# A change to a kernel

A Trainium2 kernel in raw Bass. Each change is traced through the code before it is run; then its result is given, and at the end why.

## The inputs

From the reference program:

~~~python
D_MODEL = 1024
BATCH = 1
SEQ = 256
DEPTH = 2
DEC_BATCH = 8
DEC_SEQ = 8
PAST_LEN = 2048
PAGE_SIZE = 128
BRANCH_WIDTH = D_MODEL // 2
N_BRANCH = 3
LRU_WIDTH = BRANCH_WIDTH
LRU_BLOCKS = 8
LRU_BLOCK = LRU_WIDTH // LRU_BLOCKS
CONV_WIDTH = 4
LRU_C = 8.0
MLA_HEADS = 8
QK_NOPE = 64
QK_ROPE = 32
QK_HEAD = QK_NOPE + QK_ROPE
V_HEAD = BRANCH_WIDTH // MLA_HEADS
Q_LORA = D_MODEL // 4
KV_LORA = D_MODEL // 4
ROPE_THETA = 10000.0
Q_BLOCK = 128
ATTN_SCALE = QK_HEAD ** -0.5
CHUNK = 128
SGU_WIDTH = BRANCH_WIDTH
SGU_GROUPS = 4
SGU_GROUP_DIM = SGU_WIDTH // SGU_GROUPS
D_FF = ((8 * D_MODEL + 3 * 256 - 1) // (3 * 256)) * 256
EPS = 1e-6
NEG_INF = -1e30
OFF_CQ = LRU_WIDTH
OFF_CKV = OFF_CQ + Q_LORA
OFF_KPE = OFF_CKV + KV_LORA
OFF_U = OFF_KPE + QK_ROPE
OFF_V = OFF_U + SGU_WIDTH
OFF_G = OFF_V + SGU_WIDTH
IN_WIDTH = OFF_G + N_BRANCH * D_MODEL
kernel_name = 'hybrid_rglru_mla_chunkmlp_decode_step'
~~~

The reference program's inputs, by name, type and shape:

~~~text
x_prompt: float32 [1, 256, 1024]
x_sample: float32 [8, 8, 1024]
cache_kv_latent: float32 [2, 160, 128, 256]
cache_k_rope: float32 [2, 160, 128, 32]
page_table: int32 [8, 16]
state_rglru_h: float32 [2, 8, 512]
state_rglru_conv: float32 [2, 8, 3, 512]
attn_norm: float32 [2, 1024]
w_in: float32 [2, 1024, 5152]
conv_w: float32 [2, 4, 512]
conv_b: float32 [2, 512]
lru_gate_a_w: float32 [2, 8, 64, 64]
lru_gate_a_b: float32 [2, 8, 64]
lru_gate_x_w: float32 [2, 8, 64, 64]
lru_gate_x_b: float32 [2, 8, 64]
lru_lambda: float32 [2, 512]
q_a_norm: float32 [2, 256]
w_uq: float32 [2, 256, 768]
kv_a_norm: float32 [2, 256]
w_ukv: float32 [2, 256, 1024]
q_nope_norm: float32 [2, 64]
q_rope_norm: float32 [2, 32]
k_nope_norm: float32 [2, 64]
k_rope_norm: float32 [2, 32]
sgu_ln_g: float32 [2, 512]
sgu_ln_b: float32 [2, 512]
sgu_w: float32 [2, 4, 128, 128]
sgu_b: float32 [2, 4, 128]
w_branch: float32 [2, 3, 512, 1024]
w_out: float32 [2, 1024, 1024]
ffn_norm: float32 [2, 1024]
w_gate: float32 [2, 1024, 2816]
w_up: float32 [2, 1024, 2816]
w_down: float32 [2, 2816, 1024]
~~~

## The kernel

This version passes the check below. Parts that the changes do not touch are left out, as marked.

~~~python
from contextlib import ExitStack
import numpy as np
import concourse.bass as bass
from concourse import mybir
DEPTH, D, SEQ, NB, NT = 2, 1024, 256, 8, 8
TS = NB * NT
T = SEQ + TS
KT = D // 128
H, DN, DR, DV = 8, 64, 32, 64
HT = H * NT
KVL = 256
PAGE, NPG, PAST, NPHYS = 128, 16, 2048, 160
NF = 2816 // 128
UNIT = 1024
SLOTS = 3
N_A, N_D, N_E, N_F, N_G = 19, 36, 8, 2 * NF, NF
UNITS = N_A + N_D + N_E + N_F + N_G
U_D, U_E, U_F, U_G = N_A, N_A + N_D, N_A + N_D + N_E, N_A + N_D + N_E + N_F
assert UNITS % SLOTS == 0
EPS = 1e-6
SCALE = float((DN + DR) ** -0.5)
GELU_C = float(np.sqrt(2.0 / np.pi))
ROW = KVL + 2
CHUNK = 2
NCH = NPG // CHUNK
TBUF = 4
MASKED = -1e30
RROWS, RRAW, PHALF = 4, 8, 8
ROUND = 18
MERGE = (0, 2, 1)
def _columns(parts):
    at, n = {}, 0
    for name, width in parts:
        at[name] = (n, n + width)
        n += width
    return at, n
VEC, NVEC = _columns((("attn_g", 8), ("ffn_g", 8), ("conv_w", 16), ("conv_b", 4), ("ba", 4), ("bx", 4),
                      ("lam", 4), ("qa_g", 2), ("kva_g", 2), ("qn_g", 1), ("kn_g", 1), ("qr_g", 1),
# ... lines 39 to 45 stand in the diff
    ctx = ExitStack()
    def sb(name, shape, dt=f32, on=None):
        return (on or ctx).enter_context(nc.sbuf_tensor(name, shape, dt))
    x = sb("x", [128, KT, T])
    h_hi, h_lo = sb("h_hi", [128, KT, T], f32r), sb("h_lo", [128, KT, T], f32r)
    raw = sb("raw", [128, SLOTS, UNIT])
    w_hi, w_lo = sb("w_hi", [128, SLOTS, UNIT], f32r), sb("w_lo", [128, SLOTS, UNIT], f32r)
    const = sb("const", [128, NCONST])
    ones = sb("ones", [128, 128])
    vec = sb("vec", [128, NVEC])
    rb = sb("rb", [128, T])
    small = sb("small", [128, 48])
    hlast = sb("hlast", [128, 4, 1 + NB])
    convn = sb("convn", [128, 4, 1 + NB, 3])
    table = sb("table", [1, NB * NPG], i32)
    y0_hi, y0_lo = sb("y0_hi", [128, 4, T], f32r), sb("y0_lo", [128, 4, T], f32r)
    under_y2 = ExitStack()
    v_tokens = sb("v_tokens", [128, 3, 4 * 128], on=under_y2)
    under_y2.close()
    y2_hi, y2_lo = sb("y2_hi", [128, 4, T], f32r), sb("y2_lo", [128, 4, T], f32r)
    st1 = ExitStack()
    va = sb("va", [128, 4, T], on=st1)
    ua = sb("ua", [128, 4, T], on=st1)
    xpp = sb("xpp", [128, 4, 3 + SEQ], on=st1)
# ... lines 70 to 75 left out
    y1_hi, y1_lo = sb("y1_hi", [128, 4, T], f32r), sb("y1_lo", [128, 4, T], f32r)
# ... lines 77 to 83 left out
    wv = sb("wv", [128, 2, H * DV], on=st)
    st2 = ExitStack()
    before_scores = ExitStack()
    ksq = sb("ksq", [128, 4, T], on=before_scores)
    before_scores.close()
    sp_ = sb("sp_", [128, 3, 384], on=st2)
    pst = sb("pst", [128, 3, 8], on=st2)
    beside_scores = sb("beside_scores", [128, 4 * T - 3 * 384 - 24], on=st2)
    kpe = sb("kpe", [128, T], on=st2)
    lat = sb("lat", [128, 2, T], on=st2)
    lat_hi, lat_lo = sb("lat_hi", [128, 2, T], f32r, on=st2), sb("lat_lo", [128, 2, T], f32r, on=st2)
    qn = sb("qn", [128, 4, T], on=st2)
    qpe = sb("qpe", [128, 2, T], on=st2)
    st3 = ExitStack()
    tmp8 = sb("tmp8", [128, KT, T], on=st3)
    cq = sb("cq", [128, 2, T], on=st3)
    cq_hi, cq_lo = sb("cq_hi", [128, 2, T], f32r, on=st3), sb("cq_lo", [128, 2, T], f32r, on=st3)
    rt = sb("rt", [128, 2, T], on=st3)
    wgate = sb("wgate", [128, 2, 4, 128], on=st3)
    ge = sb("ge", [128, 4, T], on=st3)
    wsp = sb("wsp", [128, 4, 128], on=st3)
    wss = sb("wss", [TS, 4, TS], on=st3)
    sbias = sb("sbias", [128, 4, T], on=st3)
    wk_raw = sb("wk_raw", [128, 2, 2, 256], on=st3)
    wkT = sb("wkT", [128, 4, 256], on=st3)
    qpz = sb("qpz", [128, H, T], on=st3)
    st3.close()
    st3 = ExitStack()
    under_keys = sb("under_keys", [128, 4, T], on=st3)
    kT = sb("kT", [128, 4, T], on=st3)
    qz = sb("qz", [128, H, T], on=st3)
    vp = sb("vp", [128, 2, H * DV], on=st3)
    pT = sb("pT", [128, 2, 384], on=st3)
    st3.close()
    st2.close()
    st4 = ExitStack()
    olatT = sb("olatT", [128, 2, H, TS], on=st4)
    olat = sb("olat", [128, KVL + 2], on=st4)
    m1 = sb("m1", [128, HT], on=st4)
    snp = sb("snp", [TS, HT], on=st4)
    mx = sb("mx", [HT, 1 + HT + 2], on=st4)
    linv = sb("linv", [128, 2], on=st4)
    beside_kpe = sb("beside_kpe", [128, 121], on=st4)
    under_merge = ExitStack()
    th = sb("th", [128, 12, T], on=under_merge)
    acc = sb("acc", [128, 4, T], on=under_merge)
    under_merge.close()
    tpage = sb("tpage", [128, TBUF, CHUNK, 384], on=st4)
    lt_hi = sb("lt_hi", [128, 2, CHUNK, 384], f32r, on=st4)
    ksqp = sb("ksqp", [128, 2, 512], on=st4)
    sraw = sb("sraw", [128, 2, NPG, HT], on=st4)
    kss = sb("kss", [128, 2, NPG, H], on=st4)
    mxh = sb("mxh", [128, NPG // 2, HT], on=st4)
    prob = sb("prob", [128, NPG, HT], on=st4)
    p_hl = sb("p_hl", [128, PHALF, 2 * HT], f32r, on=st4)
    rrow = sb("rrow", [128, RRAW, KVL], on=st4)
    beside_rows = sb("beside_rows", [128, 768], on=st4)
    lt_lo = sb("lt_lo", [128, 2, CHUNK, 256], f32r, on=st4)
    r_hi, r_lo = sb("r_hi", [128, RROWS, ROW], f32r, on=st4), sb("r_lo", [128, RROWS, KVL], f32r, on=st4)
    st4.close()
# ... lines 144 to 151 left out
    PS = ctx.enter_context(nc.psum_tensor("PS", [128, 8, 512], f32))
# ... lines 153 to 167 left out
        def at(self, l, n):
            return l * self.per_layer + (n + self.credit)
# ... lines 170 to 180 left out
    bank_free = [Signal(f"bank_free{b}", BANK_USES[b], credit=1) for b in range(8)]
# ... lines 182 to 215 left out
    gth = Signal("gelu_tanh", 2)
    gelu = Signal("gelu_ready", 2)
# ... lines 218 to 228 left out
    sgu_y = Signal("sgu_gated", 1)
    y2h = Signal("y2_hi_ready", 1)
    y2_ready = Signal("y2_ready", 1)
# ... lines 232 to 238 left out
    wk_ready = Signal("wk_split", 1)
# ... lines 240 to 256 left out
    ps_mm = Signal("prompt_scores", H)
    ps_max = Signal("prompt_max", H)
    ps_exp = Signal("prompt_exp", H)
    ps_prob = Signal("prompt_prob", H)
    ps_tr = Signal("prompt_prob_transposed", H)
    ps_pT = Signal("prompt_probT", H)
    ps_pv = Signal("prompt_pv", H)
    y1h = Signal("y1_hi_prompt", 4)
    y1p = Signal("y1_prompt", 4)
# ... lines 266 to 340 left out
    def _(sp):
        sp.dma_start(raw[:, 0, :], ins["stream"][0]).then_inc(raw_in[0].sem, 16)
        for i in range(2):
            sp.dma_start(x[:, 4 * i:4 * i + 4, :], ins["xT"][:, 4 * i:4 * i + 4, :]).then_inc(x_moved[i].sem, 16)
        for s in range(1, SLOTS):
            sp.dma_start(raw[:, s, :], ins["stream"][s]).then_inc(raw_in[s].sem, 16)
        sp.dma_start(const[:], ins["consts"]).then_inc(consts_in.sem, 16)
        sp.dma_start(table[:], ins["page_table"]).then_inc(consts_in.sem, 16)
        def stream(l, first, groups):
            with sp.Fori(0, groups) as g:
                for s in range(SLOTS):
                    sp.wait_ge(lo_done.sem, l * UNITS + (g * SLOTS + (first * SLOTS + s + 1)))
                    sp.dma_start(raw[:, s, :], ins["stream"][bass.ds(l * UNITS + (g * SLOTS + (first * SLOTS + s + SLOTS)), 1)].rearrange(
# ... lines 354 to 358 left out
        def load_tpages(l, b, c, of):
            at = of[CHUNK * c:CHUNK * c + CHUNK]
            if not (isinstance(b, int) and b == 0 and c < TBUF):
                sp.wait_ge(pt_lo.sem, pt_lo.at(l, b * NCH + (c + 1 - TBUF)))
                sp.wait_ge(pt_rope.sem, pt_rope.at(l, b * NCH + (c + 1 - TBUF)))
            for i in range(CHUNK):
                sp.dma_start(tpage[:, c % TBUF, i, :],
                             ins["tcache"][bass.ds(l * NPHYS + at[i], 1)].rearrange("o p n -> p (o n)")
                             ).then_inc(tpage_in[c % TBUF].sem, 16)
        def load_rows(l, q, m, of):
            at = of[2 * m:2 * m + 2]
            if not (isinstance(q, int) and q == 0 and m < 4):
                sp.wait_ge(rows_split.sem, rows_split.at(l, q * (NPG // 2) + (m - 3)))
            for i in range(2):
                sp.dma_start(rrow[:, (2 * m + i) % RRAW, :],
                             ins["rcache"][bass.ds(l * NPHYS + at[i], 1)].rearrange("o p n -> p (o n)")
                             ).then_inc(rows_in[m % 4].sem, 16)
        def sequence(l, b):
            of = pages_at(b)
            for c in range(NCH):
                load_tpages(l, b, c, of)
                if c == 0:
                    if not (isinstance(b, int) and b < 3):
                        load_rows(l, b - 3, 7, pages_at(b - 3))
                    if not (isinstance(b, int) and b < 2):
                        older = pages_at(b - 2)
                elif not (isinstance(b, int) and b < 2):
                    load_rows(l, b - 2, c - 1, older)
        def weights(l, u):
            sp.wait_ge(lo_done.sem, l * UNITS + (u - SLOTS + 1))
            sp.dma_start(raw[:, u % SLOTS, :], ins["stream"][bass.ds(l * UNITS + u, 1)].rearrange(
                "o p n -> p (o n)")).then_inc(raw_in[u % SLOTS].sem, 16)
        def layer(l, groups):
            stream(l, 0, 6)
            weights(l, U_D + 2)
            sp.wait_ge(latnew_ready.sem, latnew_ready.at(l, 1))
            sp.wait_ge(qn_ready.sem, qn_ready.at(l, 1))
            sp.wait_ge(sgu_y.sem, sgu_y.at(l, 1))
            of = pages_at(0)
            for c in range(NCH):
                load_tpages(l, 0, c, of)
            sequence(l, 1)
            sp.wait_ge(p_free.sem, p_free.at(l, 1))
            sequence(l, 2)
            weights(l, U_D + 3)
            weights(l, U_D + 4)
            with sp.Fori(0, (NB - 4) // 2) as i:
                sequence(l, 2 * i + 3)
                sequence(l, 2 * i + 4)
            sequence(l, NB - 1)
            q, u = NB - 2, U_D + 5
            load_rows(l, q - 1, 7, pages_at(q - 1))
            of, last = pages_at(q), pages_at(q + 1)
            for m in range(5):
                load_rows(l, q, m, of)
            weights(l, u)
            load_rows(l, q, 5, of)
            weights(l, u + 1)
            weights(l, u + 2)
            load_rows(l, q, 6, of)
            load_rows(l, q, 7, of)
            weights(l, u + 3)
            load_rows(l, q + 1, 0, last)
            load_rows(l, q + 1, 1, last)
            weights(l, u + 4)
            load_rows(l, q + 1, 2, last)
            load_rows(l, q + 1, 3, last)
# ... lines 426 to 434 left out
        sp.wait_ge(consts_in.sem, 32)
        with sp.Fori(0, DEPTH - 1) as l:
            layer(l, UNITS // SLOTS - 7)
        layer(DEPTH - 1, UNITS // SLOTS - 8)
        sp.wait_ge(x_ready.sem, (DEPTH * 2 + 1) * KT)
        sp.dma_start(outs["yT"], x[:]).then_inc(x_moved[0].sem, 16)
        sp.wait_ge(x_moved[0].sem, 32)
        sp.wait_ge(out_sent.sem, DEPTH * out_sent.per_layer)
    @block.gpsimd
    def _(pool):
        nc.gpsimd.memset(ones[:], 1.0).then_inc(consts_set.sem, 1)
        with pool.Fori(0, DEPTH) as l:
# ... lines 447 to 465 left out
            def gelu_argument(n, src):
                pool.wait_ge(gsq.sem, gsq.at(l, n + 1))
                pool.sem_inc(waits_passed, 1)
                nc.gpsimd.tensor_scalar(ge[:], ge[:], 0.044715, 1.0, ALU.mult, ALU.add)
                pool.drain()
                nc.gpsimd.tensor_tensor(ge[:], ge[:], src[:], ALU.mult).then_inc(garg.sem, 1)
            gelu_argument(0, va)
# ... lines 473 to 478 left out
            nc.gpsimd.tensor_tensor(comb_lo[:, :, :, 32:288], wk_raw[:], f(comb_hi[:, :, :, 32:288]), ALU.subtract).then_inc(wk_ready.sem, 1)
# ... lines 480 to 502 left out
            gelu_argument(1, ua)
            pool.wait_ge(vln.sem, vln.at(l, 1))
            pool.sem_inc(waits_passed, 1)
            pool.dma_start(outs["vrows"][bass.ds(l, 1)].rearrange("o p k t -> p (o k) t"), va[:, :, SEQ:T]).then_inc(out_sent.sem, 16)
            pool.wait_ge(sn_copied.sem, sn_copied.at(l, 1))
            pool.sem_inc(waits_passed, 1)
            pat = [[8, NB], [0, H], [1, NT]]
# ... lines 510 to 512 left out
            nc.gpsimd.affine_select(out=snew[:], in_=snew[:], compare_op=ALU.is_ge, fill=MASKED, base=0,
                                                pattern=[[-8, NB], [0, H], [0, NT]], channel_multiplier=1).then_inc(sn_ready.sem, 1)
# ... lines 515 to 567 left out
            pool.wait_ge(y1p.sem, y1p.at(l, 4))
# ... lines 569 to 585 left out
    def _(pe):
# ... lines 587 to 620 left out
        def project(l):
# ... lines 622 to 666 left out
            pe.wait_ge(gelu.sem, gelu.at(l, 1))
            grouped(PS[:, 1, 0:T], ones[:], [va[:, j, :] for j in range(4)]).then_inc(mean_mm.sem, 1)
# ... lines 669 to 677 left out
            grouped(PS[:, 6, 0:T], ones[:], [ge[:, j, :] for j in range(4)]).then_inc(var_mm.sem, 1)
            pe.wait_ge(wk_ready.sem, wk_ready.at(l, 1))
# ... lines 680 to 691 left out
            for k, b in ((0, 6), (1, 3)):
                pe.wait_ge(bank_free[b].sem, banks.take(l, b))
                for j in range(4):
                    last = mm(PS[:, b, 128 * j:128 * j + 128], wkT[:, j, 128 * k:128 * k + 128],
                              qz[:, 2 * j:2 * j + 2, SEQ:T], start=True, stop=True)
# ... lines 697 to 701 left out
        def spatial_and_attention_inputs(l):
            def v_transposed(c, b):
# ... lines 704 to 706 left out
                for g in range(4):
                    last = nc.tensor.transpose(PS[0:n, b, 128 * g:128 * g + 128], va[:, g, 128 * c:128 * c + n], cst("ident"))
# ... lines 709 to 716 left out
            for hh in range(4):
                last = mm(PS[:, 6, 128 * hh:128 * hh + 128], cst("sel")[:, 128 * hh:128 * hh + 128],
                          qpe[:, :, SEQ:T], start=True, stop=True)
# ... lines 720 to 722 left out
            for k in range(2):
                last = nc.tensor.transpose(PS[0:TS, 7, 128 * k:128 * k + 128], lat[:, k, SEQ:T], cst("ident"))
# ... lines 725 to 736 left out
            pe.wait_ge(bank_free[2].sem, banks.take(l, 2))
            pe.wait_ge(qpz_ready.sem, qpz_ready.at(l, 1))
            mm(PS[0:TS, 2, :], kpe[:, SEQ:T], qpz[:, :, SEQ:T], start=True, stop=False)
            for j in range(4):
                last = mm(PS[0:TS, 2, 128 * j:128 * j + 128], kT[:, j, SEQ:T], qz[:, 2 * j:2 * j + 2, SEQ:T],
                          start=False, stop=j == 3)
            last.then_inc(sn_mm.sem, 1)
        def spatial(l):
            pe.wait_ge(sgu_w.sem, sgu_w.at(l, 1))
            for g in range(4):
                pe.wait_ge(bank_free[4 + g].sem, banks.take(l, 4 + g))
                for c in range(2):
                    pe.wait_ge(vT.sem, vT.at(l, c + 1))
                    mm(PS[:, 4 + g, 128 * c:128 * c + 128], v_tokens[:, c, 128 * g:128 * g + 128], wsp[:, g, :], start=True, stop=True)
                pe.wait_ge(vT.sem, vT.at(l, 3))
                mm(PS[:, 4 + g, SEQ:T], v_tokens[0:TS, 2, 128 * g:128 * g + 128], wss[:, g, :], start=True, stop=True).then_inc(sgu_mm.sem, 1)
        def prompt_attention(l):
            def scores(h):
                b = h % 2
                pe.wait_ge(bank_free[b].sem, banks.take(l, b))
                for qt, c0, n in ((0, 0, 128), (1, 128, 256)):
                    t = slice(128 * qt, 128 * qt + 128)
                    mm(PS[:, b, c0:c0 + n], qz[:, h, t], kT[:, h // 2, 0:n], start=True, stop=False)
# ... lines 760 to 766 stand in the diff
                o = PS[64 * (h % 2):64 * (h % 2) + 64, ob, :]
                mm(o[:, 0:256], vp[:, 0, 64 * h:64 * h + 64], pT[:, h % 2, 0:256], start=True, stop=False)
                mm(o[:, 128:256], vp[:, 1, 64 * h:64 * h + 64], pT[:, h % 2, 256:384], start=False, stop=True).then_inc(ps_pv.sem, 1)
            scores(0)
            scores(1)
            spatial(l)
            pe.wait_ge(vp_ready.sem, vp_ready.at(l, 2))
            for h in range(H):
                if h + 2 < H:
                    scores(h + 2)
                b = 2 + h % 2
                pe.wait_ge(ps_prob.sem, ps_prob.at(l, h + 1))
                pe.wait_ge(bank_free[b].sem, banks.take(l, b))
                for i in range(3):
                    last = nc.tensor.transpose(PS[:, b, 128 * i:128 * i + 128], sp_[:, h % 3, 128 * i:128 * i + 128], cst("ident"))
                last.then_inc(ps_tr.sem, 1)
                if h:
                    values(h - 1)
            values(H - 1)
        def rotary_bank(p, par):
            return 4 + par if p < NPG // 2 else 6
        def keys(l, b, p, par):
            s, t, i = p % 2, p // CHUNK % 2, p % CHUNK
# ... lines 790 to 890 left out
        def pages_end_and_first_round(l):
# ... lines 892 to 927 left out
            pe.wait_ge(y2_ready.sem, y2_ready.at(l, 1))
# ... lines 929 to 938 left out
        y_tiles = [(y0_hi, y0_lo), (y1_hi, y1_lo), (y2_hi, y2_lo)]
# ... lines 940 to 1003 left out
        assert banks.base == BANK_USES, banks.base
    @block.scalar
    def _(act):
        def A(out, in_, func, **kw):
            return nc.scalar.activation(out, in_, func, **kw)
        def release(b):
            act.drain().then_inc(bank_free[b].sem, 1)
        def split(l, c, i=0, step=0):
# ... lines 1012 to 1014 left out
            A(w_hi[:, s, :], raw[:, s, :], ACT.Copy).then_inc(hi_done.sem, 1)
# ... lines 1016 to 1019 left out
        def norm(l, n, tmp):
# ... lines 1021 to 1027 left out
            release(4)
            if n == 0:
                split(l, 1)
            for j in range(4):
                act.wait_ge(ht_ready.sem, ht_ready.at(l, 4 * n + j + 1))
                A(h_hi[:, 2 * j:2 * j + 2, :], tmp[:, 2 * j:2 * j + 2, :], ACT.Copy).then_inc(hh_ready.sem, 1)
# ... lines 1034 to 1036 left out
        def evac(l, u, bank, dst, sq):
            act.wait_ge(unit_done.sem, unit_done.at(l, u + 1))
            A(dst, PS[:, bank, 0:T], ACT.Copy)
# ... lines 1040 to 1042 left out
            release(bank)
# ... lines 1044 to 1047 left out
        def conv_rows(l, u, bank):
            j = u - 2
            act.wait_ge(unit_done.sem, unit_done.at(l, u + 1))
            A(xpp[:, j, 3:], PS[:, bank, 0:SEQ], ACT.Copy)
            A(xps[:, j, :, 3:], PS[:, bank, SEQ:T].rearrange("p (b t) -> p b t", b=NB), ACT.Copy)
            act.drain().then_inc(a_copied.sem, 1)
            release(bank)
        def project(l):
# ... lines 1056 to 1064 left out
            release(5)
# ... lines 1066 to 1070 left out
            A(cq_hi[:], cq[:], ACT.Copy).then_inc(chi.sem, 1)
# ... lines 1072 to 1080 left out
            evac(l, 9, 1, va[:, 0, :], None)
# ... lines 1082 to 1084 left out
            release(6)
            release(7)
# ... lines 1087 to 1089 left out
            evac(l, 10, 2, va[:, 1, :], None)
            act.wait_ge(cscaled.sem, cscaled.at(l, 2))
            A(lat_hi[:], lat[:], ACT.Copy).then_inc(chi.sem, 1)
            split(l, 13)
            evac(l, 11, 3, va[:, 2, :], None)
            split(l, 14)
            evac(l, 12, 0, va[:, 3, :], None)
            A(ge[:], va[:], ACT.Square).then_inc(gsq.sem, 1)
            act.wait_ge(params.sem, params.at(l, 1))
            for j in range(4):
                for g, dst, hb in ((0, tr, S_HBA), (1, ti, S_HBX)):
# ... lines 1101 to 1103 left out
                    release(b)
            split(l, 15)
            for m, bank in ((0, 1), (1, 2), (2, 3), (3, 0)):
# ... lines 1107 to 1110 left out
                A(qn[:, m, :], PS[:, bank, 0:T], ACT.Copy)
                A(tmp8[:, 4 + m, :], PS[:, bank, 0:T], ACT.Square)
                act.drain().then_inc(uq_copied.sem, 1)
                release(bank)
            split(l, 16)
            for m, bank in ((0, 1), (1, 2)):
# ... lines 1117 to 1120 left out
                A(qpe[:, m, :], PS[:, bank, 0:T], ACT.Copy)
                A(tmp8[:, m, :], PS[:, bank, 0:T], ACT.Square)
                act.drain().then_inc(uq_copied.sem, 1)
                release(bank)
            act.wait_ge(garg.sem, garg.at(l, 1))
            A(ge[:], ge[:], ACT.Tanh, scale=GELU_C).then_inc(gth.sem, 1)
# ... lines 1127 to 1132 left out
            evac(l, 15, 3, ua[:, 0, :], None)
            act.wait_ge(qstat.sem, qstat.at(l, 1))
            log_mean(tmp8[:, 4:8, :], PS[:, 4:8, 0:T], DN)
            for b in range(4, 8):
                release(b)
            act.wait_ge(lru_gated.sem, lru_gated.at(l, 1))
            act.wait_ge(lru_clamped.sem, lru_clamped.at(l, 1))
            act.wait_ge(gelu.sem, gelu.at(l, 1))
            A(ge[:], mu[:], ACT.Ln, bias=ones[:, 0:1])
# ... lines 1142 to 1144 left out
            evac(l, 16, 0, ua[:, 1, :], None)
# ... lines 1146 to 1149 left out
            A(ge[:], va[:], ACT.Square).then_inc(varsq.sem, 1)
            evac(l, 17, 2, ua[:, 2, :], None)
            act.wait_ge(qstat.sem, qstat.at(l, 2))
            log_mean(tmp8[:, 0:2, :], PS[:, 4:6, 0:T], DR)
            release(4)
            release(5)
            act.wait_ge(var_mm.sem, var_mm.at(l, 1))
            log_mean(rb[:], PS[:, 6, 0:T], 512, scale=0.25)
            release(6)
            root(tmp8[:, 0:2, :]).then_inc(qrs.sem, 1)
            root(rb[:]).then_inc(sgu_rs.sem, 1)
            evac(l, 18, 3, ua[:, 3, :], None)
        def spatial_and_attention_inputs(l):
            act.wait_ge(lru_h.sem, lru_h.at(l, 1))
            A(y0_hi[:], ti[:], ACT.Copy).then_inc(y0h.sem, 1)
            act.wait_ge(qn_ready.sem, qn_ready.at(l, 1))
            for j, b in enumerate((0, 1, 2, 7)):
                act.wait_ge(kT_mm.sem, kT_mm.at(l, j + 1))
                A(kT[:, j, :], PS[:, b, 0:T], ACT.Copy)
                A(ksq[:, j, :], PS[:, b, 0:T], ACT.Square)
                act.drain().then_inc(kT_copied.sem, 1)
                release(b)
            A(ge[:], ua[:], ACT.Square).then_inc(gsq.sem, 1)
            def v_copied(c, b):
                n = 128 if c < 2 else TS
                act.wait_ge(vT_mm.sem, vT_mm.at(l, c + 1))
                A(v_tokens[0:n, c, :], PS[0:n, b, :], ACT.Copy).then_inc(vT.sem, 1)
                release(b)
            act.wait_ge(sgu_scaled.sem, sgu_scaled.at(l, 1))
            for j in range(4):
                last = A(va[:, j, :], va[:, j, :], ACT.Identity, scale=sm(S_HLN, j), bias=v("ln_b", j))
# ... lines 1181 to 1183 left out
            for b in range(4):
                release(b)
# ... lines 1186 to 1189 left out
            act.wait_ge(y0_ready.sem, y0_ready.at(l, 1))
            act.wait_ge(sel_mm.sem, sel_mm.at(l, 1))
            for jt in range(2):
                last = A(q128[:, :, 32 * jt:32 * jt + 32].rearrange("p b (h t) -> p h b t", h=4),
                         PS[:, 6, :].rearrange("p (h j b t) -> p h j b t", h=4, j=2, b=NB)[:, :, jt], ACT.Copy)
            last.then_inc(q128_hi.sem, 1)
            act.wait_ge(latT_mm.sem, latT_mm.at(l, 1))
            A(latnew[:, 0:KVL], PS[0:TS, 7, 0:KVL], ACT.Copy)
            A(latnew[:, KVL:], ones[0:TS, 0:2], ACT.Copy)
            release(7)
            for c in range(2):
                act.wait_ge(vp_mm.sem, vp_mm.at(l, c + 1))
                A(vp[:, c, :], PS[:, c, :], ACT.Copy).then_inc(vp_ready.sem, 1)
                release(c)
            act.drain().then_inc(latnew_ready.sem, 1)
            act.wait_ge(garg.sem, garg.at(l, 2))
            A(ge[:], ge[:], ACT.Tanh, scale=GELU_C).then_inc(gth.sem, 1)
        def prompt_attention(l):
            def exps(h):
                s, cols = h % 3, pst[:, h % 3, :]
                act.wait_ge(ps_max.sem, ps_max.at(l, h + 1))
                A(sp_[:, s, 0:128], sp_[:, s, 0:128], ACT.Exp, scale=SCALE, bias=cols[:, 2:3], accum_out=cols[:, 4:5])
                A(sp_[:, s, 128:384], sp_[:, s, 128:384], ACT.Exp, scale=SCALE, bias=cols[:, 3:4], accum_out=cols[:, 5:6])
# ... lines 1213 to 1228 stand in the diff
                act.wait_ge(ps_tr.sem, ps_tr.at(l, h + 1))
                if h >= 2:
# ... lines 1231 to 1238 stand in the diff
            A(lt_hi[:, c % 2], tpage[:, c % TBUF], ACT.Copy).then_inc(pt_hi.sem, 1)
        def seq_log(l, b, par):
            act.wait_ge(pk_ss.sem, pk_ss.at(l, b * NPG + NPG))
            A(kss[:, par], kss[:, par], ACT.Ln, scale=1.0 / DN, bias=eps_t)
        def seq_rs(l, b, par):
            act.drain()
            A(kss[:, par], kss[:, par], ACT.Exp, scale=-0.5).then_inc(s_rs.sem, 1)
        def page_rows_hi(l, q, m):
            act.wait_ge(rows_in[m % 4].sem, rows_in[m % 4].at(l, rows_pair(q, m)))
            if not (isinstance(q, int) and q == 0 and m < 2):
                act.wait_ge(pv_mm.sem, pv_mm.at(l, q * NPG + (2 * m - 2)))
            at, src = slice(2 * (m % 2), 2 * (m % 2) + 2), slice(2 * (m % 4), 2 * (m % 4) + 2)
            A(r_hi[:, at, 0:KVL], rrow[:, src, :], ACT.Copy).then_inc(rows_hi.sem, 1)
        def seq_exp(l, b, par):
            act.wait_ge(s_sub.sem, s_sub.at(l, b + 1))
            if not (isinstance(b, int) and b == 0):
                act.wait_ge(p_split.sem, p_split.at(l, b * 4))
            A(prob[:], nope(par), ACT.Exp, scale=SCALE)
            A(snp[:], snp[:], ACT.Exp, scale=SCALE).then_inc(s_exp.sem, 1)
        def sequence(l, b, par, tail=True, last=False):
            q0 = 0 if par else 288
            if not (isinstance(b, int) and b < 2):
                act.wait_ge(s_exp.sem, s_exp.at(l, b - 1))
            for p in range(NPG):
# ... lines 1263 to 1272 left out
                A(sraw[:, par, p, :].rearrange("p (g c) -> p g c", g=2), PS[:, 2 * s:2 * s + 2, q0:q0 + 32], ACT.Copy).then_inc(pk_s.sem, 1)
# ... lines 1274 to 1293 left out
        def gate(l, r, j):
# ... lines 1295 to 1298 left out
            release(j % 4)
        def merged_hi(l, k):
            act.wait_ge(mg_sum.sem, mg_sum.at(l, k + 1))
            A(mg_hi[:, k, :], acc[:, k % 4, :], ACT.Copy).then_inc(mgh.sem, 1)
        def pages_end_and_first_round(l):
# ... lines 1304 to 1339 left out
            A(y1_hi[:, :, SEQ:T], PS[:, 6, 0:4 * TS].rearrange("p (j t) -> p j t", j=4), ACT.Copy).then_inc(yvh.sem, 1)
# ... lines 1341 to 1352 left out
        def ffn(l):
# ... lines 1354 to 1361 left out
            release(4)
            for j in range(4):
                act.wait_ge(ht_ready.sem, ht_ready.at(l, 4 + j + 1))
                A(h_hi[:, 2 * j:2 * j + 2, :], tmpf[:, 2 * j:2 * j + 2, :], ACT.Copy).then_inc(hh_ready.sem, 1)
            def hidden(fi, c, i, step, bank, s):
# ... lines 1367 to 1373 left out
                A(dst, fhd[:, s, :], ACT.Copy).then_inc(ff_h.sem, 1)
# ... lines 1375 to 1393 left out
    def _(dve):
        V = nc.vector
        def release(b):
            dve.drain().then_inc(bank_free[b].sem, 1)
# ... lines 1398 to 1401 left out
        def lo(out, whole, hi_):
            return V.tensor_tensor(out, whole, f(hi_), ALU.subtract)
        def over(t, n, at=1):
            return t.rearrange("p (o t) -> p o t", o=1).to_broadcast([t.shape[0], n, t.shape[1]])
        def lru_parameters(l):
# ... lines 1407 to 1412 left out
            V.tensor_tensor(sm(S_GQK), v("qn_g"), v("kn_g"), ALU.mult)
        def lru_softplus_start(l):
# ... lines 1415 to 1420 left out
            V.tensor_tensor(s, s, sm(S_E, 0, 4), ALU.mult)
            dve.drain()
            V.tensor_tensor(q, s, s, ALU.mult)
            V.memset(p, 1.0 / 17.0)
            dve.drain()
        def lru_softplus_terms(odds):
            q, p = sm(S_Q, 0, 4), sm(S_P, 0, 4)
            for odd in odds:
                V.tensor_tensor(p, p, q, ALU.mult)
# ... lines 1430 to 1432 left out
        def lru_softplus_end(l):
            s, q, p = sm(S_S, 0, 4), sm(S_Q, 0, 4), sm(S_P, 0, 4)
            V.tensor_tensor(p, p, s, ALU.mult)
            V.tensor_scalar(q, v("lam", 0, 4), -1.0, 0.0, ALU.mult, ALU.max)
            dve.drain()
            V.scalar_tensor_tensor(q, p, 2.0, q, ALU.mult, ALU.add)
# ... lines 1439 to 1441 left out
        def norm(l, n, tmp, gain):
# ... lines 1443 to 1447 left out
            def pair_lo(j):
                dve.wait_ge(hh_ready.sem, hh_ready.at(l, 4 * n + j + 1))
                lo(h_lo[:, 2 * j:2 * j + 2, :], tmp[:, 2 * j:2 * j + 2, :], h_hi[:, 2 * j:2 * j + 2, :]).then_inc(h_ready.sem, 1)
            for j in range(4):
                for m in (2 * j, 2 * j + 1):
                    last = V.scalar_tensor_tensor(tmp[:, m, :], x[:, m, :], v(gain, m), rb[:], ALU.mult, ALU.mult)
                last.then_inc(ht_ready.sem, 1)
                if j:
                    pair_lo(j - 1)
            pair_lo(3)
# ... lines 1458 to 1460 left out
        def project(l):
# ... lines 1462 to 1464 left out
            def conv(j):
                dve.wait_ge(a_copied.sem, a_copied.at(l, 2 + j + 1))
                outs_ = (xc[:, j, 0:SEQ], xc[:, j, SEQ:T].rearrange("p (b t) -> p b t", b=NB))
                srcs = (lambda k: xpp[:, j, k:k + SEQ], lambda k: xps[:, j, :, k:k + NT])
                for o, src in zip(outs_, srcs):
                    V.tensor_scalar(o, src(0), v("conv_w", j), v("conv_b", j), ALU.mult, ALU.add)
                for k in (1, 2, 3):
                    dve.drain()
                    for o, src in zip(outs_, srcs):
                        last = V.scalar_tensor_tensor(o, src(k), v("conv_w", 4 * k + j), o, ALU.mult, ALU.add)
# ... lines 1475 to 1486 left out
            for k in range(2):
                last = V.scalar_tensor_tensor(cq[:, k, :], cq[:, k, :], v("qa_g", k), rt[:, 0, :], ALU.mult, ALU.mult)
# ... lines 1489 to 1494 left out
            lo(cq_lo[:], cq[:], cq_hi[:]).then_inc(clo.sem, 1)
# ... lines 1496 to 1500 left out
            V.tensor_copy(convn[:, :, 0, :], xpp[:, :, SEQ:SEQ + 3])
# ... lines 1502 to 1505 left out
            for k in range(2):
                last = V.scalar_tensor_tensor(lat[:, k, :], lat[:, k, :], v("kva_g", k), rt[:, 1, :], ALU.mult, ALU.mult)
            last.then_inc(cscaled.sem, 1)
            V.scalar_tensor_tensor(kpe[:], kpe[:], v("kr_g"), rt[:, 0, :], ALU.mult, ALU.mult).then_inc(cscaled.sem, 1)
            split(l, 12)
            dve.wait_ge(chi.sem, chi.at(l, 2))
            lo(lat_lo[:], lat[:], lat_hi[:]).then_inc(clo.sem, 1)
# ... lines 1513 to 1515 left out
            V.scalar_tensor_tensor(ti[:], ti[:], 1.0, xc[:], ALU.add, ALU.mult).then_inc(lru_gated.sem, 1)
# ... lines 1517 to 1520 left out
            V.tensor_tensor(rt[:, 1, :], PS[:, 4, 0:T], cst("sin"), ALU.mult)
            release(4)
            V.tensor_tensor(kpe[:], kpe[:], cst("cos"), ALU.mult)
            dve.drain()
            V.tensor_tensor(kpe[:], kpe[:], rt[:, 1, :], ALU.add).then_inc(kpe_ready.sem, 1)
            dve.wait_ge(gth.sem, gth.at(l, 1))
            V.scalar_tensor_tensor(va[:], ge[:], 1.0, va[:], ALU.add, ALU.mult).then_inc(gelu.sem, 1)
# ... lines 1528 to 1531 left out
            V.tensor_tensor(mu[:], mu[:], ge[:], ALU.subtract).then_inc(lru_diff.sem, 1)
            split(l, 18)
            dve.wait_ge(mean_mm.sem, mean_mm.at(l, 1))
            V.scalar_tensor_tensor(va[:], over(PS[:, 1, 0:T], 4), -1.0 / 512, va[:], ALU.mult, ALU.add).then_inc(centred.sem, 1)
            release(1)
            dve.wait_ge(qrs.sem, qrs.at(l, 1))
            dve.wait_ge(q_zeroed.sem, q_zeroed.at(l, 1))
            for r in range(2):
                rows = slice(64 * r, 64 * r + 64)
                last = V.scalar_tensor_tensor(qz[rows].rearrange("p (j r) t -> p r j t", r=2)[:, r], qn[rows], sm(S_GQK)[rows],
                                              tmp8[rows, 4:8, :], ALU.mult, ALU.mult)
# ... lines 1543 to 1546 left out
            V.scalar_tensor_tensor(ti[:], ti[:], 0.5, mu[:], ALU.mult, ALU.mult)
            dve.drain()
            first_a = tr[:, :, SEQ:T].rearrange("p j (b t) -> p j b t", b=NB)[:, :, :, 0]
            first_b = ti[:, :, SEQ:T].rearrange("p j (b t) -> p j b t", b=NB)[:, :, :, 0]
            first_m = mu[:, :, SEQ:T].rearrange("p j (b t) -> p j b t", b=NB)[:, :, :, 0]
            V.tensor_tensor(first_m, first_a, v("h0", 0, 4 * NB).rearrange("p (j b) -> p j b", j=4), ALU.mult)
            dve.drain()
            V.tensor_tensor(first_b, first_b, first_m, ALU.add)
            V.memset(first_a, 0.0)
            dve.drain()
            for j in range(4):
                V.tensor_tensor_scan(ti[:, j, :], tr[:, j, :], ti[:, j, :], 0.0, ALU.mult, ALU.add)
            dve.drain()
            V.tensor_copy(hlast[:, :, 0], ti[:, :, SEQ - 1])
            V.tensor_copy(hlast[:, :, 1:], ti[:, :, SEQ:T].rearrange("p j (b t) -> p j b t", b=NB)[:, :, :, NT - 1])
            dve.drain().then_inc(lru_h.sem, 1)
            dve.wait_ge(qrs.sem, qrs.at(l, 2))
            V.scalar_tensor_tensor(qpe[:], qpe[:], v("qr_g"), tmp8[:, 0:2, :], ALU.mult, ALU.mult).then_inc(qn_ready.sem, 1)
        def spatial_and_attention_inputs(l):
            dve.wait_ge(sgu_rs.sem, sgu_rs.at(l, 1))
            V.tensor_tensor(va[:], va[:], over(rb[:], 4), ALU.mult).then_inc(sgu_scaled.sem, 1)
            dve.wait_ge(abs_mm.sem, abs_mm.at(l, 1))
            for k, b in ((0, 6), (1, 3)):
                last = V.tensor_copy(qabs[:, k].rearrange("p b (h t) -> p h b t", h=H),
                                     PS[:, b, :].rearrange("p (h b t) -> p h b t", h=H, b=NB))
            last.then_inc(abs_ready.sem, 1)
            for b in (6, 3):
                release(b)
            dve.wait_ge(y0h.sem, y0h.at(l, 1))
            lo(y0_lo[:], ti[:], y0_hi[:]).then_inc(y0_ready.sem, 1)
            dve.wait_ge(qrot_mm.sem, qrot_mm.at(l, 2))
            V.tensor_tensor(tmp8[:, 2:4, :], PS[:, 4:6, 0:T], over(cst("sin"), 2), ALU.mult)
            release(4)
            release(5)
            V.tensor_tensor(qpe[:], qpe[:], over(cst("cos"), 2), ALU.mult)
            dve.drain()
            V.tensor_tensor(qpe[:], qpe[:], tmp8[:, 2:4, :], ALU.add).then_inc(qpe_ready.sem, 1)
            dve.wait_ge(krs.sem, krs.at(l, 1))
            V.tensor_tensor(kT[:], kT[:], ksq[:], ALU.mult).then_inc(kT_ready.sem, 1)
            dve.wait_ge(q128_hi.sem, q128_hi.at(l, 1))
            for r in (1, 3):
                rows = slice(32 * r, 32 * r + 32)
                for jt in range(2):
                    dst = q128[rows, :, 32 * jt:32 * jt + 32].rearrange("p b (h t) -> p h b t", h=4)
                    src = PS[rows, 6, :].rearrange("p (h j b t) -> p h j b t", h=4, j=2, b=NB)[:, :, jt]
# ... lines 1592 to 1606 stand in the diff
                s, cols = h % 3, pst[:, h % 3, :]
                dve.wait_ge(ps_mm.sem, ps_mm.at(l, h + 1))
                V.tensor_tensor(sp_[:, s, :], PS[:, h % 2, 0:384], cst("mask"), ALU.add)
                release(h % 2)
                V.tensor_reduce(cols[:, 0:1], sp_[:, s, 0:128], AX.X, ALU.max)
                V.tensor_reduce(cols[:, 1:2], sp_[:, s, 128:384], AX.X, ALU.max)
                dve.drain()
                V.tensor_scalar_mul(cols[:, 2:4], cols[:, 0:2], -SCALE).then_inc(ps_max.sem, 1)
            masked_max(0)
            masked_max(1)
            dve.wait_ge(sn_mm.sem, sn_mm.at(l, 1))
# ... lines 1618 to 1646 stand in the diff
        def finished_scores(l, b, par, second):
            dve.wait_ge(s_rs.sem, s_rs.at(l, b + 1))
            dve.wait_ge(pk_s.sem, pk_s.at(l, b * NPG + NPG))
            half = NPG // 2
            at, bank = (slice(half, NPG), 6) if second else (slice(0, half), 4 + par)
            inv = kss[:, par, at].rearrange("p a (h o) -> p a h o", o=1).to_broadcast([128, half, H, NT])
            by_head = sraw[:, par, at].rearrange("p a (h t) -> p a h t", h=H)
            V.tensor_tensor(by_head, by_head, inv, ALU.mult)
            dve.drain()
            into = sraw[:, par, at].rearrange("p a c -> p (a c)")
            last = V.tensor_tensor(into, into, PS[:, bank, :], ALU.add)
            last.then_inc(s_rot.sem, 1)
        def of_seq(t, b):
            return t[:, b, :] if isinstance(b, int) else t[:, bass.ds(b, 1), :].rearrange("p o c -> p (o c)")
        def halves_max(l, b, par):
            dve.drain()
            V.tensor_tensor(mxh[:], sraw[:, par, 0:NPG // 2], sraw[:, par, NPG // 2:NPG], ALU.max)
        def page_max(l, b, par):
            dve.drain()
            V.tensor_reduce(m1[:], mxh[:].rearrange("p a c -> p c a"), AX.X, ALU.max)
            dve.drain()
            V.tensor_tensor(m1[0:TS, :], m1[0:TS, :], of_seq(snew, b), ALU.max).then_inc(s_m1.sem, 1)
        def row_max(l, b, par):
            dve.wait_ge(s_m1T.sem, s_m1T.at(l, b + 1))
# ... lines 1671 to 1688 left out
        def keep(l, b, bank):
            dve.wait_ge(s_oT.sem, s_oT.at(l, b + 1))
            for k in range(2):
                last = V.tensor_copy(olatT[:, k, :, bass.ds(b * NT, NT)],
                                     PS[:, bank, 192 + 64 * k:256 + 64 * k].rearrange("p (h t) -> p h t", h=H))
            last.then_inc(s_done.sem, 1)
        def sequence(l, b, par, tail=True, older=True, last=False):
            for p in range(NPG):
                s = p % 2
                if p % CHUNK == 0:
                    if p + CHUNK < NPG:
                        pages_lo(l, b, p // CHUNK + 1)
                    elif not last:
                        pages_lo(l, b + 1, 0)
                dve.wait_ge(pk_sq.sem, pk_sq.at(l, b * NPG + (p + 1)))
                V.tensor_reduce(kss[:, par, p, :], ksqp[:, s, :].rearrange("p (h c) -> p h c", h=H), AX.X, ALU.add).then_inc(pk_ss.sem, 1)
# ... lines 1705 to 1730 left out
        def branch(l, r, o):
# ... lines 1732 to 1738 left out
            if n == 0:
                V.scalar_tensor_tensor(acc[:, a, :], th[:, j, :], 1.0, PS[:, a, 0:T], ALU.add, ALU.mult)
                release(a)
            else:
                V.scalar_tensor_tensor(th[:, j, :], th[:, j, :], 1.0, PS[:, a, 0:T], ALU.add, ALU.mult)
                release(a)
                last = V.tensor_tensor(acc[:, a, :], acc[:, a, :], th[:, j, :], ALU.add)
                if n == MERGE[2]:
                    last.then_inc(mg_sum.sem, 1)
        def merged_lo(l, k):
            dve.wait_ge(mgh.sem, mgh.at(l, k + 1))
            lo(mg_lo[:, k, :], acc[:, k % 4, :], mg_hi[:, k, :]).then_inc(mg.sem, 1)
        def pages_end_and_first_round(l):
# ... lines 1752 to 1784 left out
            lo(y1_lo[:, :, SEQ:T], PS[:, 6, 0:4 * TS].rearrange("p (j t) -> p j t", j=4), y1_hi[:, :, SEQ:T]).then_inc(y1_ready.sem, 1)
# ... lines 1786 to 1803 left out
        def ffn(l):
            for m in range(KT):
                split(l, U_E + m + 2)
                dve.wait_ge(unit_done.sem, unit_done.at(l, U_E + m + 1))
                V.scalar_tensor_tensor(x[:, m, :], PS[:, m % 4, 0:T], 0.5, x[:, m, :], ALU.mult, ALU.add).then_inc(x_ready.sem, 1)
                release(m % 4)
            norm(l, 1, tmpf, "ffn_g")
            def hidden(fi, c, i, step, gb, ub, s):
# ... lines 1812 to 1814 left out
                V.scalar_tensor_tensor(fth[:, s, :], fth[:, s, :], 1.0, PS[:, gb, 0:T], ALU.add, ALU.mult)
                release(gb)
                split(l, c + 3, i, step)
                dve.wait_ge(unit_done.sem, unit_done.at(l, u + 2))
                V.tensor_tensor(fhd[:, s, :], fth[:, s, :], PS[:, ub, 0:T], ALU.mult).then_inc(ff_p.sem, 1)
                release(ub)
                dve.wait_ge(ff_h.sem, ff_h.at(l, fi + 1))
                if isinstance(fi, int):
                    lo(hid_lo[:, fi, :], fhd[:, s, :], hid_hi[:, fi, :]).then_inc(hid.sem, 1)
                else:
                    lo(hid_lo[:, bass.ds(fi, 1), :].rearrange("p o t -> p (o t)"), fhd[:, s, :],
# ... lines 1826 to 1835 left out
            for m in range(KT):
# ... lines 1837 to 1840 left out
                V.scalar_tensor_tensor(x[:, m, :], PS[:, m, 0:T], 0.5, x[:, m, :], ALU.mult, ALU.add).then_inc(x_ready.sem, 1)
                release(m)
# ... lines 1843 to 1862 left out
def _layer_stream(p, l):
# ... lines 1864 to 1866 left out
    uq = p["w_uq"][l].reshape(256, H, DN + DR)
# ... lines 1868 to 1895 left out
def _constants():
# ... lines 1897 to 1904 left out
    pos = np.concatenate([np.arange(SEQ), np.tile(PAST + np.arange(NT), NB)]).astype(np.float32)
# ... lines 1906 to 1923 left out
def _layout(p):
    L = range(DEPTH)
    ukv = p["w_ukv"].reshape(DEPTH, 2, 128, H, DN + DV)
# ... lines 1927 to 1949 left out
def kernel(**inputs):
# ... lines 1951 to 1966 left out
    return (y[:SEQ].reshape(1, SEQ, D), y[SEQ:].reshape(NB, NT, D),
            lat[:, :SEQ].reshape(DEPTH, 1, SEQ, KVL), kpe[:, :SEQ].reshape(DEPTH, 1, SEQ, DR),
            hl[:, :1], cn[:, :1],
            lat[:, SEQ:].reshape(DEPTH, NB, NT, KVL), kpe[:, SEQ:].reshape(DEPTH, NB, NT, DR),
            hl[:, 1:], cn[:, 1:], vr.reshape(DEPTH, NB, NT, 512))
~~~

## The check

Each version is built for the chip and then run in the instruction-level simulator with its race detector on. The run must end, and the outputs must be finite and agree with the reference within bounds. A version can fail by a data race, a semaphore race, a deadlock, NaN or inf, wrong values, a read of memory that it has not written, or a refusal by the build. The simulator fills memory that was never written with NaN and refuses most reads of bytes that still belong to an earlier tile.

## Change 1, to the kernel above

~~~diff
--- before.py
+++ after.py
@@ -39,7 +39,7 @@
                       ("kr_g", 1), ("ln_g", 4), ("ln_b", 4), ("h0", 4 * NB), ("conv0", 4 * NB * 3)))
 CONST, NCONST = _columns((("ident", 128), ("blk64", 128), ("blk32", 128), ("rot", 128), ("sel", 512),
                           ("cos", T), ("sin", T), ("mask", 384), ("fold", 128)))
-BANK_USES = [36, 36, 35, 35, 13, 18, 16, 8]
+BANK_USES = [36, 36, 35, 35, 12, 17, 17, 9]
 def build_program(nc, ins, outs):
     f32, f32r, i32 = mybir.dt.float32, mybir.dt.float32r, mybir.dt.int32
     ALU, ACT, AX = mybir.AluOpType, mybir.ActivationFunctionType, mybir.AxisListType
@@ -760,7 +760,7 @@
                     last = mm(PS[:, b, c0:c0 + n], qpz[:, h, t], kpe[:, 0:n], start=False, stop=True)
                 last.then_inc(ps_mm.sem, 1)
             def values(h):
-                ob = 4 + (h // 2) % 2
+                ob = 4 + h // 2
                 if h % 2 == 0:
                     pe.wait_ge(bank_free[ob].sem, banks.take(l, ob))
                 pe.wait_ge(ps_pT.sem, ps_pT.at(l, h + 1))
@@ -1213,16 +1213,14 @@
                 act.drain().then_inc(ps_exp.sem, 1)
             def pair_hi(j):
                 act.wait_ge(ps_pv.sem, ps_pv.at(l, 2 * j + 2))
-                A(y1_hi[:, j, 0:SEQ], PS[:, 4 + j % 2, 0:SEQ], ACT.Copy).then_inc(y1h.sem, 1)
+                A(y1_hi[:, j, 0:SEQ], PS[:, 4 + j, 0:SEQ], ACT.Copy).then_inc(y1h.sem, 1)
             exps(0)
             for h in range(H):
                 if h + 1 < H:
                     exps(h + 1)
-                if h == 0:
+                if h == 4:
                     act.wait_ge(sgu_y.sem, sgu_y.at(l, 1))
                     A(y2_hi[:], va[:], ACT.Copy).then_inc(y2h.sem, 1)
-                if h == 2:
-                    act.wait_ge(y2_ready.sem, y2_ready.at(l, 1))
                 if h == 1:
                     act.wait_ge(qpz_ready.sem, qpz_ready.at(l, 1))
                     pages_hi(l, 0, 0)
@@ -1231,8 +1229,11 @@
                     act.wait_ge(ps_pv.sem, ps_pv.at(l, h - 1))
                 A(pT[:, h % 2, :], PS[:, 2 + h % 2, 0:384], ACT.Copy).then_inc(ps_pT.sem, 1)
                 release(2 + h % 2)
-                if h and h % 2 == 0:
-                    pair_hi(h // 2 - 1)
+                if h == 6:
+                    act.wait_ge(y2_ready.sem, y2_ready.at(l, 1))
+                    pair_hi(0)
+                    pair_hi(1)
+            pair_hi(2)
             pair_hi(3)
         def pages_hi(l, b, c):
             act.wait_ge(tpage_in[c % TBUF].sem, tpage_in[c % TBUF].at(l, tpages_all(b, c)))
@@ -1592,15 +1593,18 @@
                     last = V.tensor_tensor(dst, src, f(dst), ALU.subtract)
             last.then_inc(q128_ready.sem, 1)
             release(6)
-        def spatial(l):
-            dve.wait_ge(gth.sem, gth.at(l, 2))
-            V.scalar_tensor_tensor(ua[:], ge[:], 1.0, ua[:], ALU.add, ALU.mult).then_inc(gelu.sem, 1)
+        def spatial_sums(l):
             dve.wait_ge(sgu_mm.sem, sgu_mm.at(l, 4))
             dve.wait_ge(small_in.sem, small_in.at(l, 64))
             dve.wait_ge(out_sent.sem, out_sent.at(l, 80))
             V.tensor_tensor(va[:], PS[:, 4:8, 0:T], sbias[:], ALU.add)
             for b in range(4, 8):
                 release(b)
+        def spatial_gelu(l):
+            dve.wait_ge(gth.sem, gth.at(l, 2))
+            V.scalar_tensor_tensor(ua[:], ge[:], 1.0, ua[:], ALU.add, ALU.mult).then_inc(gelu.sem, 1)
+        def spatial_gated(l):
+            dve.drain()
             V.scalar_tensor_tensor(va[:], ua[:], 0.5, va[:], ALU.mult, ALU.mult).then_inc(sgu_y.sem, 1)
         def prompt_attention(l):
             def masked_max(h):
@@ -1618,29 +1622,40 @@
             V.tensor_copy(snew[:].rearrange("p b (h t) -> p h b t", h=H),
                                        PS[0:TS, 2, :].rearrange("p (h b t) -> p h b t", h=H, b=NB)).then_inc(sn_copied.sem, 1)
             release(2)
-            spatial(l)
-            for h in range(H):
+            def normalised(h):
                 s, cols = h % 3, pst[:, h % 3, :]
                 dve.wait_ge(ps_exp.sem, ps_exp.at(l, h + 1))
                 V.reciprocal(cols[:, 6:8], cols[:, 4:6])
                 dve.drain()
                 V.tensor_scalar_mul(sp_[:, s, 0:128], sp_[:, s, 0:128], cols[:, 6:7])
                 V.tensor_scalar_mul(sp_[:, s, 128:384], sp_[:, s, 128:384], cols[:, 7:8]).then_inc(ps_prob.sem, 1)
-                if h + 2 < H:
-                    masked_max(h + 2)
-                if h == 0:
-                    dve.wait_ge(y2h.sem, y2h.at(l, 1))
-                    lo(y2_lo[:], va[:], y2_hi[:]).then_inc(y2_ready.sem, 1)
-                if h == 2:
-                    dve.wait_ge(wk_ready.sem, wk_ready.at(l, 1))
-                    pages_lo(l, 0, 0)
-                if h % 2 and h > 1:
-                    pair_lo(l, h // 2 - 1)
-            pair_lo(l, 3)
+            normalised(0)
+            spatial_sums(l)
+            masked_max(2)
+            normalised(1)
+            masked_max(3)
+            normalised(2)
+            masked_max(4)
+            spatial_gelu(l)
+            normalised(3)
+            masked_max(5)
+            spatial_gated(l)
+            normalised(4)
+            masked_max(6)
+            dve.wait_ge(wk_ready.sem, wk_ready.at(l, 1))
+            pages_lo(l, 0, 0)
+            normalised(5)
+            masked_max(7)
+            dve.wait_ge(y2h.sem, y2h.at(l, 1))
+            lo(y2_lo[:], va[:], y2_hi[:]).then_inc(y2_ready.sem, 1)
+            normalised(6)
+            normalised(7)
+            for j in range(4):
+                pair_lo(l, j)
         def pair_lo(l, j):
             dve.wait_ge(y1h.sem, y1h.at(l, j + 1))
-            lo(y1_lo[:, j, 0:SEQ], PS[:, 4 + j % 2, 0:SEQ], y1_hi[:, j, 0:SEQ]).then_inc(y1p.sem, 1)
-            release(4 + j % 2)
+            lo(y1_lo[:, j, 0:SEQ], PS[:, 4 + j, 0:SEQ], y1_hi[:, j, 0:SEQ]).then_inc(y1p.sem, 1)
+            release(4 + j)
         def pages_lo(l, b, c):
             dve.wait_ge(pt_hi.sem, pt_hi.at(l, b * NCH + (c + 1)))
             lo(lt_lo[:, c % 2], tpage[:, c % TBUF, :, 0:256], lt_hi[:, c % 2, :, 0:256]).then_inc(pt_lo.sem, 1)
~~~

### Trace

**Step 1. Inventory.**
- `BANK_USES`: banks 4, 5, 6, 7 go from 13, 18, 16, 8 to 12, 17, 17, 9.
- PE `values`: `ob` goes from 4,5,4,5 to 4,5,6,7 over head pairs.
- ACT `pair_hi`: reads bank `4 + j`. The y2_hi copy moves from h==0 to h==4, the `y2_ready` wait from h==2 to h==6. Pairs 0 and 1 move to h==6, pairs 2 and 3 after the loop.
- DVE `spatial`: split into `spatial_sums` (PSUM 4..7, va), `spatial_gelu` (ge, ua, `gth`, `gelu`) and `spatial_gated` (ua, va, `sgu_y`).
- DVE `prompt_attention`: unrolled order; all `pair_lo` at the end.
- DVE `pair_lo`: reads and releases bank `4 + j`.

**Step 2. Bank counts.** Formerly pairs 0..3 took 4,5,4,5; now each of 4,5,6,7 is taken once. The deltas -1, -1, +1, +1 match 13→12, 18→17, 16→17, 8→9. `if h % 2 == 0` gives one take per pair, and `release(4 + j)` gives one release per pair. PE takes 4..7 in `spatial` first, and `spatial_sums` releases all four before any pair can enter. The assertion on `banks.base` stays satisfied.

**Step 3. Is there a cycle in the new order?** DVE `normalised(0)` needs `exps(0)`, which needs `masked_max(0)`: available. `spatial_sums` needs `sgu_mm` 4; PE runs `spatial(l)` before the head loop, so it is independent of probabilities. `out_sent` 80 was also awaited here before; the visible vrows DMA on Pool follows `gelu_argument(1, ua)` and needs neither `gelu` 2 nor `sn_copied`. The remaining sends are left out.
At h=0 PE runs `scores(2)` (bank 0 freed by `masked_max(0)`) and transposes 0. At h=1 it runs `scores(3)`, transposes 1, and `values(0)` after bank 4 is free.
ACT at h=4 runs `exps(5)` after `masked_max(5)`, then waits for `sgu_y`; DVE issues `spatial_gated` straight after `masked_max(5)`. DVE waits for `y2h` after `masked_max(7)`, which needs PE's `scores(7)` at h=5; that needs ACT's pT copies through h=3 and `values(3)`, all earlier. ACT at h=6 needs `ps_tr` 7, hence `normalised(6)`, which follows y2_lo. `y2_ready` is then already issued. `pages_lo` needs `pt_hi` 1, raised by ACT at h=1. The visible waits form no cycle.

**Step 4. Do score slots stay safe?** `masked_max(3)` overwrites `sp_` slot 0. It waits for `ps_mm` 4, raised by `scores(3)` at PE h=1, behind transposes 0; the Trainium skill's TensorE page says matmuls complete in program order. `masked_max(4)` on slot 1 follows transposes 1 the same way. Slots are ordered as formerly.

**Step 5. Banks of the pairs.** `pair_hi(j)` waits for `ps_pv` 2j+2, so both heads of bank 4+j are done. `pair_lo(j)` waits for `y1h` j+1, so ACT's read precedes DVE's. PE is by then in other banks. No collision arises from the new indices.

**Step 6. What does the late `spatial_gelu` read?** It reads `ge` and `ua`. Formerly that was ahead of `normalised(0)`, hence ahead of every transpose and every pT copy. Does anything overwrite `ge` in between? The allocation has two successive `st3` stacks over one base. In fp32 elements per partition, with T = 320, the first holds:
- tmp8 0..2560
- cq 2560..3200, cq_hi to 3840, cq_lo to 4480
- rt to 5120
- wgate 5120..6144
- ge 6144..7424

The second, after `st3.close()`, holds:
- under_keys 0..1280
- kT 1280..2560
- qz 2560..5120
- vp 5120..6144
- pT 6144..6912

So pT lies on the first 768 elements of ge. The layout agrees with use elsewhere: kT lands on tmp8[:,4:8] while tmp8[:,2:4], under `under_keys`, is still live; vp lands exactly on wgate and is written before ACT's last Tanh on ge. The padding names fit this stacking.

**Step 7. Trace pT writes against the read of ge.** pT slot 0 is 6144..6528, that is ge[:,0,:] and ge[:,1,0:64]. Slot 1 is 6528..6912, that is ge[:,1,64:320] and ge[:,2,0:128].
For h=0, ACT waits for `ps_tr` 1 and runs `A(pT[:, h % 2, :], ...)`. `ps_tr` 1 needs only `ps_prob` 1 from `normalised(0)`. PE then waits for `ps_pT` 1 in `values(0)` at its h=1, and only at h=2 issues `scores(4)`. DVE's `masked_max(4)` waits for `ps_mm` 5 and precedes `spatial_gelu`. Hence the slot-0 write is ordered before the read: the Tanh result there is replaced by probabilities on every schedule. ua, then va and y2, would be wrong.

**Step 8. Are the next writes ordered at all?** For h=1, ACT issues `exps(2)`, then `pages_hi`, then waits for `ps_tr` 2 and writes slot 1. Before `spatial_gelu`, DVE's latest waits are `ps_exp` 3, raised by `exps(2)` ahead of that write, and `ps_mm` 5, raised by `scores(4)`, which PE issues before `values(1)` waits for `ps_pT` 2. Neither covers the slot-1 write. In the other direction, ACT's waits `ps_tr` 2 and `qpz_ready` do not come from `spatial_gelu`. `gth` 2 was raised before all of this. ACT's write and DVE's read of ge[:,1,64:320] are unordered.
For h=2 ACT rewrites slot 0 after `ps_tr` 3, which needs `ps_prob` 3 from `normalised(2)`. That also precedes `spatial_gelu`, so this write is unordered with the read too. The two engines have separate streams, and the Trainium skill says they synchronise only through semaphores.

**Step 9. Remaining moves.** `spatial_gated` has `dve.drain()` and intervening work behind ua and va. The y2_hi copy overlays v_tokens, but `sgu_y` follows `sgu_mm` 4, so those reads are finished. y1 writes follow `y2_ready`, so va and ua are dead if y1 overlays them; those allocation lines are partly left out. `pages_lo` only moves later.

**Step 10. Weighing.** Bank counts, slot reuse and waits close. The delayed gelu does not: pT shares bytes with ge. One overwrite is ordered and corrupts values, seen only when outputs are compared. Two further writes, h=1 and h=2, have no ordering with the DVE read, and the race detector meets these during the run. The forecast is a data race between ACT's pT copy and DVE's `spatial_gelu`, with wrong values behind it.

Verdict before the run: it fails with a data race (chance of passing: 4 in 100).

### Result

The version read memory that it had not written, or went out of bounds.

~~~text
RuntimeError: Attempt to read data for sbuf tensor ge (id: 58) accessed memory that's potentially conflicting with
  - pT (line 48, 
~~~

## Trying a fix

Steps 6 to 8 found it: the refused read of `ge` (id: 58) is `spatial_gelu`, and `pT`, cut at line 48, owns those bytes. Moving that read before `normalised(0)` restores the order. `spatial_gated` must also precede `normalised(3)`, because SP awaits `sgu_y` before `load_tpages`.

~~~diff
--- before.py
+++ after.py
@@ -1630,4 +1630,5 @@
                 V.tensor_scalar_mul(sp_[:, s, 0:128], sp_[:, s, 0:128], cols[:, 6:7])
                 V.tensor_scalar_mul(sp_[:, s, 128:384], sp_[:, s, 128:384], cols[:, 7:8]).then_inc(ps_prob.sem, 1)
+            spatial_gelu(l)
             normalised(0)
             spatial_sums(l)
@@ -1637,8 +1638,7 @@
             normalised(2)
             masked_max(4)
-            spatial_gelu(l)
+            spatial_gated(l)
             normalised(3)
             masked_max(5)
-            spatial_gated(l)
             normalised(4)
             masked_max(6)
~~~

The drain in `normalised(0)` finishes the gelu before `ps_prob` 1 permits any pT write. The second move breaks a hidden cycle: ACT at h == 1 waits for `tpage_in`, SP for `sgu_y`, and `spatial_gated` stood behind `normalised(3)`, which needs `exps(3)` from h == 2. Now only `masked_max(4)` precedes it, and `scores(4)` needs nothing later than pT of head 0. Counts and space are unchanged. Left-out waits and overlays remain the risk. Chance of passing: 86 in 100.

The patched version passed the check.

The run confirms the two moves together, not each alone; the patched version was not run on a chip. It cures the overlap and gives up the delayed gelu and one head's delay of the gate. The printed lines do not settle what SP's `sgu_y` wait guards. "Steps 6 to 8 found it" holds for steps 6 and 7 alone. "only `masked_max(4)` precedes it" is false: three `normalised` calls and `masked_max(2)`, `masked_max(3)` do too. `scores(4)` also follows the `ps_prob` 2 wait.

## Why change 1 failed

The deciding rule comes from the check: most reads of bytes that another tensor has since taken are refused, this read of `ge` among them, however well the write and the read are ordered. Before the change, `spatial(l)` read the Tanh result ahead of `normalised(0)`, so no probability copy could come first.

A second rule holds for the hang: an engine in program order cannot raise a signal from work that stands behind a wait which needs that signal. `sgu_y` was formerly raised ahead of `normalised(0)`.

A chip would be harmed (not run): the code makes `spatial_gelu` take probabilities for Tanh results, and the same version would also hang.

The trace in hindsight. Steps 6 and 7 found the overlap and the ordered overwrite. Step 10 then ranked the writes that step 8 calls unordered first, "the race detector meets these during the run", although step 7's fault was the certain one. An ordered read of overlaid bytes calls for the ownership check described under "The check". Step 10 also repeats the errors of steps 3 and 8: the waits do not close, and its two further writes are ordered with the read.

Step 3 was false: "The visible waits form no cycle." It never followed `pages_hi` at h==1 into `tpage_in`, and so missed SP's wait for `sgu_y`. By the printed lines that is a deadlock; no run showed it, as `spatial_gelu` fails first. The patched version raises `sgu_y` before `normalised(3)`, which breaks the cycle.

Step 8 was false for the same reason: its two writes are not unordered with the read. Both follow `pages_hi` on ACT, which waits for `tpage_in`, which is raised by DMAs that SP issues only after `sgu_y`, and `sgu_y` follows `spatial_gelu`. They are ordered behind the read, and the blocked `pages_hi` keeps either from being reached, so there was no race to report. In the patched version the gelu is finished before `normalised(0)` lets any of these writes start.

To carry over. When a read is moved later past writes to an overlaid allocation, compute both offsets and, if the overwrite is ordered first, forecast the refused read rather than a race. When a semaphore increment moves later, follow every engine that waits for it, the DMA queue included, back to the work now ahead of it.
